# A change to a kernel

A Trainium2 kernel in raw Bass. Each change is traced through the code before it is run; then its result is given, and at the end why.

## The inputs

From the reference program:

~~~python
D_MODEL = 1024
BATCH = 1
SEQ = 1024
DEPTH = 2
N_META = 16
CHUNK = 64
Q_BLOCK = 128
MIX_WIDTH = D_MODEL
LRU_WIDTH = MIX_WIDTH // 2
LRU_BLOCKS = 8
LRU_BLOCK_DIM = LRU_WIDTH // LRU_BLOCKS
LRU_CONV = 4
LRU_C = 8.0
ATT_WIDTH = MIX_WIDTH - LRU_WIDTH
DIFF_HEADS = 4
DIFF_HEAD_DIM = ATT_WIDTH // (2 * DIFF_HEADS)
V_HEAD_DIM = 2 * DIFF_HEAD_DIM
ROPE_THETA = 10000.0
D_FF = 3 * D_MODEL
FFN_CONV = 3
NORM_EPS = 1e-6
SUBLN_EPS = 1e-5
IN_WIDTH = 2 * LRU_WIDTH + 3 * ATT_WIDTH
NEG_INF = -1e30
kernel_name = "hymba_rglru_diffattn_convffn"
_drawn_inputs = setup_inputs
def setup_inputs(seed: int = 0) -> dict:
    key = jax.random.key(seed)
    ks = jax.random.split(key, 26)
    f32 = jnp.float32
    L = DEPTH
    def nrm(k, shape, scale):
        return jax.random.normal(k, shape, f32) * scale
    def gain(k, shape):
        return 1.0 + 0.02 * jax.random.normal(k, shape, f32)
    u = jax.random.uniform(ks[13], (L, LRU_WIDTH), f32, 0.9, 0.999)
    s = u ** (1.0 / LRU_C)
    a_param = jnp.log(s) - jnp.log1p(-s)
    return {
        "x": nrm(ks[0], (BATCH, SEQ, D_MODEL), 1.0),
        "meta_tokens": nrm(ks[1], (N_META, D_MODEL), 1.0),
        "ln_mix_pre": gain(ks[2], (L, D_MODEL)),
        "ln_mix_post": gain(ks[3], (L, D_MODEL)),
        "ln_ffn_pre": gain(ks[4], (L, D_MODEL)),
        "ln_ffn_post": gain(ks[5], (L, D_MODEL)),
        "w_in": nrm(ks[6], (L, D_MODEL, IN_WIDTH), D_MODEL ** -0.5),
        "lru_conv_w": nrm(ks[7], (L, LRU_CONV, LRU_WIDTH), LRU_CONV ** -0.5),
        "lru_conv_b": nrm(ks[8], (L, LRU_WIDTH), 0.01),
        "lru_wa": nrm(ks[9], (L, LRU_BLOCKS, LRU_BLOCK_DIM, LRU_BLOCK_DIM), LRU_BLOCK_DIM ** -0.5),
        "lru_ba": nrm(ks[10], (L, LRU_BLOCKS, LRU_BLOCK_DIM), 0.01),
        "lru_wx": nrm(ks[11], (L, LRU_BLOCKS, LRU_BLOCK_DIM, LRU_BLOCK_DIM), LRU_BLOCK_DIM ** -0.5),
        "lru_bx": nrm(ks[12], (L, LRU_BLOCKS, LRU_BLOCK_DIM), 0.01),
        "lru_a_param": a_param,
        "lru_out_norm": gain(ks[14], (L, LRU_WIDTH)),
        "lam_q1": nrm(ks[15], (L, DIFF_HEAD_DIM), 0.1),
        "lam_k1": nrm(ks[16], (L, DIFF_HEAD_DIM), 0.1),
        "lam_q2": nrm(ks[17], (L, DIFF_HEAD_DIM), 0.1),
        "lam_k2": nrm(ks[18], (L, DIFF_HEAD_DIM), 0.1),
        "diff_subln": gain(ks[19], (L, V_HEAD_DIM)),
        "w_out": nrm(ks[20], (L, MIX_WIDTH, D_MODEL), MIX_WIDTH ** -0.5),
        "w_up": nrm(ks[21], (L, D_MODEL, 2 * D_FF), D_MODEL ** -0.5),
        "ffn_conv_w": nrm(ks[22], (L, FFN_CONV, D_FF), FFN_CONV ** -0.5),
        "ffn_conv_b": nrm(ks[23], (L, D_FF), 0.01),
        "w_down": nrm(ks[24], (L, D_FF, D_MODEL), D_FF ** -0.5),
    }
def setup_inputs(seed=0):
    import zlib
    import numpy as np
    out = dict(_drawn_inputs(seed))
    spreads = {}
    factors = {'ln_ffn_post': 3.368,
     'lru_ba': 28.223,
     'lru_bx': 8.0,
     'lru_out_norm': 10.381,
     'lam_q2': 2.746,
     'diff_subln': 13.201,
     'ffn_conv_b': 6.987}
    for name, (base, spread) in spreads.items():
        noise = np.random.default_rng([zlib.crc32(name.encode()), seed]).standard_normal(out[name].shape)
        drawn = base * np.exp(spread * noise) if base else spread * noise
        out[name] = __import__('jax').numpy.asarray(drawn.astype(out[name].dtype))
    for name, factor in factors.items():
        out[name] = (out[name] * factor).astype(out[name].dtype)
    return out
~~~

## The kernel

This version passes the check below. Parts that the changes do not touch are left out, as marked.

~~~python
import concourse.bass as bass
from concourse import mybir
from contextlib import ExitStack
F32 = mybir.dt.float32
F32R = mybir.dt.float32r
ACT = mybir.ActivationFunctionType
ALU = mybir.AluOpType
AX_X = mybir.AxisListType.X
P = 128
L, D, SEQ, META = 2, 1024, 1024, 16
DC = D // P
TOK = META + SEQ
NT, TW = 3, 348
T = NT * TW
LRU_CH, HEADS, DH = 4, 4, 64
# ... lines 16 to 19 left out
NQ = 9
# ... lines 21 to 23 left out
CONV_W, CONV_B, GATE_BA, GATE_BX, A_PAR, OUT_NORM, SUBLN, LAM = 32, 48, 52, 56, 60, 64, 68, 69
FCONV_W, FCONV_B = 128, 128 + 72
# ... lines 26 to 30 left out
    def inc(self, name):
        assert self.names[self.n % len(self.names)] == name, (name, self.names[self.n % len(self.names)])
        self.n += 1
        return self.sem, 1
    def at(self, name, k):
        return self.sem, k * len(self.names) + (2 * len(self.names) + self.names.index(name) + 1)
def trunk(nc, t, out):
    ctx = ExitStack()
    with ctx:
        base = (nc.sbuf_base + 63) // 64 * 64
        def at(name, off, shape, dt=F32):
            return nc.alloc_sbuf_tensor_at(name, [P, *shape], dt, offset=base + off)
# ... lines 43 to 46 left out
        RAW = [at(f"raw{i}", o + 4096 * i, [DC, P]) for i in range(2)]
        o += 8192
        SLOT = o
# ... lines 50 to 56 left out
        OT = [at(f"o_tok{i}", SLOT + 16384 + 15360 + 512 * i, [P]) for i in range(2)]
        o += 32768
        REG = o
# ... lines 60 to 75 left out
        OSQ = at("o_square", REG + 32320, [P])
# ... lines 77 to 93 left out
        SM = at("small", o, [64]); o += 256
        CST = at("cst", o, [8]); o += 64
# ... lines 96 to 107 left out
        EPS_D, EPS_S, ONE = CST[:, 0:1], CST[:, 1:2], CST[:, 2:3]
        every = []
        def steps(name, names):
            s = Steps(ctx.enter_context(nc.semaphore(name)), names)
            every.append((name.rsplit("_", 1)[1], s))
            return s
        def ahead(eng, which):
            for owner, s in every:
                if owner == which:
                    eng.sem_inc(s.sem, 2 * len(s.names))
# ... lines 118 to 127 left out
        past_pe, past_dve, past_po, past_act = sem("past_pe"), sem("past_dve"), sem("past_po"), sem("past_act")
# ... lines 129 to 135 left out
        def rounds(i):
            a0 = 5 if i == NQ - 2 else 7
            r = [range(0, min(3, i + 1)), range(3, min(a0, i + 1)), range(a0, i + 1)]
            return [list(b) for b in r if len(b)]
# ... lines 140 to 148 left out
        pj_pe = steps("proj_pe", [f"u{u}" for u in range(9)])
        pj_dve = steps("proj_dve", [f"{x}{u}" for u in range(9) for x in (("ev", "sn") if u < 6 else ("ev",))])
        pj_act = steps("proj_act", [f"z{u}_{j}" for u in range(6) for j in range(4)])
        pj_po = steps("proj_pool", [f"{x}{u}" for u in range(6) for x in ("cs", "ad")])
        qk_act, qk_dve = steps("qk_act", ["qh", "kh"]), steps("qk_dve", ["ql", "kl"])
        h_pe = ["s0a", "s0b", "vt"]
        h_act = ["p0", "vh", "q0", "vm"]
        h_dve = ["mx0", "nb0", "my0", "nc0", "vz", "vl", "vm", "r0", "u0", "x0", "z0"]
        for i in range(NQ):
            n, nr, more = i + 1, len(rounds(i)), i + 1 < NQ
            h_pe += [f"t{i}_0"] + ([f"t{i}_1"] if nr > 1 else [])
            h_act += [f"th{i}_0"] + ([f"th{i}_1"] if nr > 1 else [])
            h_dve += [f"tl{i}_0"] + ([f"tl{i}_1"] if nr > 1 else [])
            h_act += [f"oa{i - 1}"] if i else []
            if more:
                h_pe += [f"s{n}a"]
                h_act += [f"p{n}"]
                h_dve += [f"mx{n}", f"nb{n}"]
            h_dve += [f"ob{i - 1}"] if i else []
            if nr > 2:
# ... lines 169 to 188 stand in the diff
        tail_dve = steps("tail_dve", [f"l{c}" for c in range(DC)] + ["zero"])
        res_out, res_in = sem("stream_stored"), sem("stream_loaded")
        wo_pe = steps("wout_pe", ["m0", "m1"])
        wo_act = steps("wout_act", ["y0", "sq0", "y1", "sq1"])
        wo_dve = steps("wout_dve", ["ss0", "ss1"])
        def boundary(name):
# ... lines 195 to 197 left out
            for j in range(2):
                dd += ([f"res{j}"] if name == "f" else []) + [f"t{j}", f"hn{j}"]
                aa += [f"hh{j}", f"sq{j}"]
            dd += ["hl0", "ss0", "hl1", "ss1"]
            return (steps(name + "post_pe", ["stat"]), steps(name + "post_act", a), steps(name + "post_dve", d),
                    steps(name + "mix_dve", dd), steps(name + "mix_act", aa),
                    steps(name + "pre_pe", ["stat"]), steps(name + "pre_act", ["std"]),
                    steps(name + "pre_dve", ["rstd"]))
        Wb = boundary("w")
        Fb = boundary("f")
        up_pe = steps("up_pe", ["g0", "v0", "g1", "v1"])
        up_dve = steps("up_dve", [f"{x}{j}" for j in range(2) for x in ("pad", "ev", "c1", "c0", "gr", "f", "fl")])
        up_act = steps("up_act", [f"{x}{j}" for j in range(2) for x in ("c2", "ge", "fh")])
        dn_pe = steps("down_pe", [f"m{m}" for m in range(DC)])
        dn_dve = steps("down_dve", [f"a{m}" for m in range(DC)])
        ps_act = steps("postsq_act", [f"sq{m}" for m in range(DC)])
# ... lines 214 to 219 left out
        N_HEAD, N_WOUT, N_UP = 12, 24, 32
# ... lines 221 to 224 left out
        def _(sp):
            sp.wait_ge(rows_zero, 1)
            n = 0
            def rows(r0, src, count, tl=0):
                sp.dma_start(ROWS[r0:r0 + count, :, tl, :], src.rearrange("l (r p) -> r l p", p=P)).then_inc(rows_in, 16)
# ... lines 230 to 253 left out
            def load(dst, src, r, l, n, back):
                sp.wait_ge(*ready(n - back, l))
                sp.dma_start(dst, src).then_inc(raw_in[r], 16)
            w_in = t["w_in"].rearrange("l (k p) n -> l p k n", p=P)
            w_out = t["w_out"].rearrange("l (k p) n -> l p k n", p=P)
            w_up = t["w_up"].rearrange("l (k p) n -> l p k n", p=P)
            w_dn = t["w_down"].rearrange("l (g p) (m n) -> l g p m n", p=P, n=P)
            def sl(w, l, c0):
                return w[bass.ds(l, 1), :, :, bass.ds(c0, P)].rearrange("a p k n -> p (a k) n")
# ... lines 263 to 265 left out
            with sp.Fori(0, L) as l:
# ... lines 267 to 269 left out
                with sp.Fori(0, LRU_CH) as c:
                    load(RAW[0][:], sl(w_in, l, c * P), 0, l, c * 3, 2)
                    load(RAW[1][:], sl(w_in, l, c * P + 512), 1, l, c * 3 + 1, 2)
# ... lines 273 to 275 left out
                            src = t[nm].rearrange("l (c e) a b -> l c e a b", e=2)
                            src = src[bass.ds(l, 1), bass.ds(c, 1), e].rearrange("x y a b -> a (x y) b")
                            sp.dma_start(BD[64 * e:64 * e + 64, j:j + 1, 64 * e:64 * e + 64], src).then_inc(raw_in[2], 16)
                with sp.Fori(0, HEADS) as h:
                    load(RAW[0][:], sl(w_in, l, h * P + 1024), 0, l, h * 3 + N_HEAD, 1)
# ... lines 281 to 289 stand in the diff
                def up(g, n):
                    for j in range(G):
                        load(RAW[0][:], sl(w_up, l, g * 256 + P * j), 0, l, n + 2 * j, 2)
                        load(RAW[1][:], sl(w_up, l, g * 256 + (FF + P * j)), 1, l, n + (2 * j + 1), 2)
                def down(g, n):
                    for j in range(G):
                        load(RAW[j][:], dn(l, g * G + j), j, l, n + j, 2)
                up(0, N_UP)
                with sp.Fori(1, NG) as g:
# ... lines 299 to 301 left out
            ot = out[0].rearrange("(b p) d -> b p d", p=P)
            for b in range(8):
                sp.wait_ge(ep_act, 2 * b + 2)
                sp.dma_start(ot[b], OUTB[b % 2][:, :]).then_inc(out_done[b % 2], 16)
# ... lines 306 to 308 left out
        def _(po):
# ... lines 310 to 314 left out
            po.wait_ge(w_chain, 2)
# ... lines 316 to 319 left out
            def split(n, l, raw, hi, lo, gain):
# ... lines 321 to 325 left out
                nc.gpsimd.tensor_tensor(hi, raw, g, ALU.mult).then_inc(w_chain, 1)
                nc.gpsimd.tensor_tensor(raw, raw, g, ALU.mult).then_inc(w_chain, 1)
                po.wait_ge(w_chain, l * CH + n * 2 + (C0 + 2))
                nc.gpsimd.tensor_tensor(lo, raw, hi.bitcast(F32), ALU.subtract).then_inc(w_ready, 1)
            def piece(n, l, r, count, slot, gain):
                per = [52, 48, 4][r]
                step = 64 if r == 2 else 16
                po.wait_ge(raw_in[r], l * (per * step) + count * step + step)
                if r == 2:
                    split(n, l, BD[:], BDH[:], BDL[:], gain)
                else:
                    split(n, l, RAW[r][:], WH[slot][:], WL[slot][:], gain)
            ahead(po, "pool")
            po.wait_ge(start_dve, 1)
            po.wait_ge(start_pe, 1)
            for b in range(9):
                t0, rows = (0, META) if b == 0 else (META + P * (b - 1), P)
                po.wait_ge(x_dve, 2 * b + 1)
                nc.gpsimd.tensor_tensor(ACC[:, :, t0:t0 + rows], HH[:, :, t0:t0 + rows].bitcast(F32),
                                        HL[:, :, t0:t0 + rows].bitcast(F32), ALU.add).then_inc(x_po, 1)
            with po.Fori(0, L) as l:
                po.wait_ge(cur_ready, l + 1)
                po.wait_ge(*up_pe.at("v1", l * NG - 1))
                po.wait_ge(*dn_pe.at("m7", l * NG - 1))
                po.sem_inc(past_po, 1)
                with po.Fori(0, LRU_CH) as c:
                    k = l * LRU_CH + c
                    po.wait_ge(*lru_pe.at("x", k - 1))
                    piece(c * 3, l, 0, c, 0, MIX_PRE)
                    po.wait_ge(*lru_pe.at("g", k - 1))
                    piece(c * 3 + 1, l, 1, c, 1, MIX_PRE)
                    po.wait_ge(*lru_pe.at("i", k - 1))
                    piece(c * 3 + 2, l, 2, c, 2, None)
                po.wait_ge(*lru_pe.at("g", l * LRU_CH + 3))
                po.sem_inc(past_po, 1)
                def rope(u, k):
                    e, t_ = divmod(u, 3)
                    tl = slice(TW * t_, TW * t_ + TW)
                    po.wait_ge(*pj_dve.at(f"sn{u}", k))
                    nc.gpsimd.tensor_tensor(XYZ[:, 0, :], XYZ[:, 0, :], COS[:, tl], ALU.mult).then_inc(*pj_po.inc(f"cs{u}"))
                    po.wait_ge(*pj_po.at(f"cs{u}", k))
# ... lines 367 to 391 stand in the diff
                            if prev is not None and j == 0:
                                po.wait_ge(*up_pe.at(f"{nm}1", prev))
                            if j == 1:
                                po.wait_ge(*up_pe.at(f"{nm}0", l * NG + g))
                            piece(n + (2 * j + e), l, e, (c0, c1)[e] + j, e, FFN_PRE)
                def down(g, n, c0, c1):
                    po.wait_ge(*dn_pe.at("m7", l * NG + g - 1))
                    for j in range(G):
                        piece(n + j, l, j, (c0, c1)[j], 2 + j, None)
                po.wait_ge(*wo_pe.at("m1", l * 4 + 3))
                up(0, N_UP, 16, 12, None)
                with po.Fori(1, NG) as g:
# ... lines 404 to 407 left out
        def _(pe):
# ... lines 409 to 418 left out
            def project(ps, slot):
                return product(ps, WH[slot], WL[slot], *hs(slot))
# ... lines 421 to 433 left out
            pe.matmul(M7[:, 0:2 * L], ONES[:, :], SM[:, 0:2 * L], start=True, stop=True).then_inc(start_pe, 1)
# ... lines 435 to 446 left out
            with pe.Fori(0, L) as l:
                pe.wait_ge(*Fb[7].at("rstd", l - 1))
                pe.wait_ge(*s0_dve.at("rstd", 0))
                pe.sem_inc(past_pe, 1)
                with pe.Fori(0, LRU_CH) as c:
# ... lines 452 to 454 left out
                    project(A, 0).then_inc(*lru_pe.inc("x"))
                    pe.wait_ge(*ready(c * 3 + 1, l))
                    pe.wait_ge(*lru_act.at("i", k - 1))
                    project(B, 1).then_inc(*lru_pe.inc("g"))
# ... lines 459 to 476 left out
                def head(k, early, late):
                    def scores(i, mp):
# ... lines 479 to 482 left out
                        pe.wait_ge(*hd_act.at(f"{'pq'[mp]}{i - 1}", k) if i else hd_act.at(f"{'pq'[mp]}8", k - 1))
                        if i == 1 and mp == 0:
                            pe.wait_ge(*hd_dve.at("vl", k))
                        if i == 0 and mp == 0:
                            pe.wait_ge(*hd_dve.at("tl8_1", k - 1))
                        elif i == 8 and mp == 0:
                            pe.wait_ge(*hd_dve.at("tl7_1", k))
                        elif i == 8:
                            pe.wait_ge(*hd_dve.at("ob6", k))
# ... lines 492 to 503 left out
                                              start=False, stop=True)
                        m.then_inc(*hd_pe.inc(f"s{i}{'ab'[mp]}"))
                    def turn(i, r):
                        if r == 0:
                            pe.wait_ge(*hd_dve.at("z0" if i == 0 else f"x{i}", k))
# ... lines 509 to 525 stand in the diff
                    scores(0, 1)
                    pe.wait_ge(*pj_dve.at("ev8", k))
                    pe.wait_ge(*hd_act.at("oc8", k - 1))
                    for b in range(NQ):
                        t0 = META + P * (b - 1) if b else 0
                        m = pe.transpose(AF[:, 512 + (b - 1) * P:512 + b * P] if b else M7[:, 0:P], VN[:, t0:t0 + P],
                                         IDENT[:, 0:P])
                    m.then_inc(*hd_pe.inc("vt"))
                    for i in range(NQ):
                        turn(i, 0)
                        if len(rounds(i)) > 1:
                            turn(i, 1)
                        if i + 1 < NQ:
                            scores(i + 1, 0)
                        if len(rounds(i)) > 2:
                            turn(i, 2)
# ... lines 542 to 549 stand in the diff
                        else:
                            pe.wait_ge(*hd_act.at("q0", k))
                        if i == 7:
                            pe.wait_ge(*hd_act.at("q8", k))
                        o_ = B[:, 0, 0:2 * P]
                        for b in range(i + 1):
                            ph, pl = PTH[:, b, :], PTLB[:, b - 3, :] if b >= 3 else PTLA[:, b, :]
                            vv = VV[:, b, :, :].rearrange("p a b -> p (a b)")
                            pe.matmul(o_, ph, vv, start=(b == 0), stop=False)
# ... lines 559 to 564 stand in the diff
                        pe.wait_ge(*pj_dve.at(f"ev{u - 2}", l * 4))
                    unit(u, 0, l * 4, (M6, M7)[u % 2])
                pe.wait_ge(*lru_act.at("i", l * 4 + 3))
                pe.wait_ge(*lru_dve.at("ss", l * 4 + 3))
                stat(A, S[2]).then_inc(*ln_pe.inc("stat"))
                pe.wait_ge(*ln_act.at("std", l))
                pe.sem_inc(past_pe, 1)
                with pe.Fori(0, HEADS - 1) as h:
                    k = l * HEADS + h
                    def first_half(u):
                        pe.wait_ge(*(pj_dve.at(f"ev{u - 1}", k + 1) if u else pj_dve.at("ev8", k)))
                        unit(u, h + 1, k + 1, M6, range(0, DC // 2))
                    def second_half(u):
                        unit(u, h + 1, k + 1, M6, range(DC // 2, DC))
                    head(k, first_half, second_half)
                head(l * HEADS + 3, lambda i: None, lambda i: None)
                pe.wait_ge(*tail_dve.at("zero", l))
                pe.wait_ge(*hd_dve.at("ob8", l * 4 + 3))
                pe.sem_inc(past_pe, 1)
                with pe.Fori(0, DC // 2) as m_:
                    for j, ps in enumerate((A, B)):
                        pe.wait_ge(*ready(m_ * 2 + (N_WOUT + j), l))
                        pe.wait_ge(*wo_act.at(f"sq{j}", l * 4 + m_ - 1))
                        project(ps, j).then_inc(*wo_pe.inc(f"m{j}"))
# ... lines 589 to 593 left out
                def up(g, n, prev):
                    for j in range(G):
                        for e, ps in enumerate((A, B)):
# ... lines 597 to 604 left out
                            project(ps, e).then_inc(*up_pe.inc(f"{'gv'[e]}{j}"))
# ... lines 606 to 651 left out
        def _(ac):
            def act(dst, src, f, **kw):
                return nc.scalar.activation(dst, src, f, **kw)
# ... lines 655 to 659 left out
            act(SM[:, 8:8 + 2 * L], M7[:, 0:2 * L], ACT.Exp).then_inc(start_act, 1)
            ac.wait_ge(start_dve, 6)
            act(SM[:, 24:32], SM[:, 16:24], ACT.Exp, scale=-1.0).then_inc(start_act, 1)
            for b in range(9):
# ... lines 664 to 671 left out
                act(SQ8[:, :, 0:rows], src, ACT.Square).then_inc(x_act, 1)
            ac.wait_ge(*s0_pe.at("stat", 0))
            std(RSTD, A, D, EPS_D).then_inc(*s0_act.inc("std"))
            with ac.Fori(0, L) as l:
                with ac.Fori(0, LRU_CH) as c:
                    k = l * LRU_CH + c
                    ac.wait_ge(*lru_dve.at("xev", k))
                    act(XC[:, :], XPAD[:, 3:3 + T], ACT.Identity, scale=col(c + (CONV_W + 12)),
                        bias=col(c + CONV_B)).then_inc(*lru_act.inc("c3"))
# ... lines 681 to 685 left out
                    act(tt(RA[:, :]), AT, ACT.Sigmoid, bias=col(c + GATE_BA)).then_inc(*lru_act.inc("r"))
                    ac.wait_ge(*lru_pe.at("i", k))
                    act(tt(IB[:, :]), BT, ACT.Sigmoid, bias=col(c + GATE_BX)).then_inc(*lru_act.inc("i"))
                    ac.wait_ge(*lru_act.at("r", k))
                    ac.wait_ge(*lru_dve.at("ss", k - 1))
                    act(S[1][:, 0:T], RA[:, :], ACT.Tanh, scale=col(c + NEG_C)).then_inc(*lru_act.inc("t"))
                    ac.wait_ge(*lru_act.at("t", k))
                    act(RA[:, :], RA[:, :], ACT.Exp, scale=col(c + POS_C)).then_inc(*lru_act.inc("a"))
                    ac.wait_ge(*lru_dve.at("m2", k))
                    act(S[0][:, 0:T], S[0][:, 0:T], ACT.Sqrt).then_inc(*lru_act.inc("m"))
                def swap(u, k):
# ... lines 697 to 701 left out
                    for j in range(4):
                        a, b = 32 * j, 32 * (j ^ 1)
                        act(XYZ[a:a + 32, 2, :], XYZ[b:b + 32, 1, :], ACT.Copy).then_inc(*pj_act.inc(f"z{u}_{j}"))
# ... lines 705 to 709 left out
                def head(row, k, swaps, last):
                    def exp(i, mp):
                        keys, c0 = META + P * i, columns(i)[0]
                        ps, dst = (AF, BFL)[mp], (S[i % 2], S[2])[mp]
                        ac.wait_ge(*hd_dve.at(f"{('nb', 'nc')[mp]}{i}", k))
                        if mp == 1 and i >= 1:
                            ac.wait_ge(*hd_dve.at(f"x{i - 1}", k))
                        if mp == 0 and i >= 2:
                            ac.wait_ge(*hd_pe.at(f"t{i - 2}_{len(rounds(i - 2)) - 1}", k))
                        act(dst[:, 0:keys], ps[:, c0:c0 + keys], ACT.Exp, scale=DH ** -0.5, bias=SM[:, 34 + mp:35 + mp],
                            accum_out=SM[:, 36 + mp + 2 * (i % 2):37 + mp + 2 * (i % 2)]
                            ).then_inc(*hd_act.inc(f"{'pq'[mp]}{i}"))
                    def turned(i, r):
                        ac.wait_ge(*hd_pe.at(f"t{i}_{r}", k))
                        if i >= 1 and r == 0:
                            ac.wait_ge(*hd_pe.at(f"pv{i - 1}", k))
                        b, ps = rounds(i)[r], (M7, A[:, 0, :], M7)[r]
                        act(PTH[:, b[0]:b[0] + len(b), :], ps[:, 0:len(b) * P].rearrange("p (a b) -> p a b", b=P),
                            ACT.Copy).then_inc(*hd_act.inc(f"th{i}_{r}"))
                    def out_hi(i):
                        ac.wait_ge(*hd_pe.at(f"pv{i}", k))
# ... lines 731 to 743 stand in the diff
                        act(ACC[:, bass.ds(row, 1), q0:q0 + qn].rearrange("p a b -> p (a b)"), M7[:, 3 * P:3 * P + qn],
                            ACT.Copy, scale=col(HEAD_GAIN)).then_inc(*hd_act.inc(f"oc{i}"))
                    exp(0, 0)
                    ac.wait_ge(*hd_pe.at("vt", k))
                    ac.wait_ge(*hd_pe.at("pv8", k - 1))
                    act(VV[:, 1:NQ, 0, :], AF[:, 512:512 + 8 * P].rearrange("p (a b) -> p a b", b=P),
                        ACT.Copy).then_inc(*hd_act.inc("vh"))
                    exp(0, 1)
                    ac.wait_ge(*hd_dve.at("vz", k))
                    act(VV[0:META, 0, 0, :], M7[0:META, 0:P], ACT.Copy).then_inc(*hd_act.inc("vm"))
                    for i in range(NQ):
                        n, nr, more = i + 1, len(rounds(i)), i + 1 < NQ
                        turned(i, 0)
                        if nr > 1:
                            turned(i, 1)
                        if i:
                            out_hi(i - 1)
                        if more:
                            exp(n, 0)
# ... lines 763 to 776 stand in the diff
                    swap(u, l * 4)
                split_qk(l * 4)
                ac.wait_ge(*ln_pe.at("stat", l))
                std(S[1], A, 512, EPS_D).then_inc(*ln_act.inc("std"))
                with ac.Fori(0, HEADS - 1) as h:
                    k = l * HEADS + h
                    def swaps(i):
                        if 1 <= i <= 6:
                            swap(i - 1, k + 1)
                        elif i == 8:
                            split_qk(k + 1)
                    head(h + 4, k, swaps, lambda: None)
                def split_chunk(c):
                    ac.wait_ge(*pj_pe.at("u8", l * 4 + 3))
                    if c >= 4:
                        ac.wait_ge(*hd_act.at("oc8", l * 4 + c - 4))
                    act(HH[:, c, :], ACC[:, c, :], ACT.Copy).then_inc(*tail_act.inc(f"h{c}"))
                head(7, l * HEADS + 3, lambda i: split_chunk(i - 1) if 1 <= i <= 7 else None, lambda: split_chunk(7))
                with ac.Fori(0, DC // 2) as m:
                    for j, ps in enumerate((AT, BT)):
                        kk = l * 4 + m
                        ac.wait_ge(*wo_pe.at(f"m{j}", kk))
# ... lines 799 to 801 left out
                        act(tt(S[j][:, 0:T]), ps, ACT.Square).then_inc(*wo_act.inc(f"sq{j}"))
                def mix(Bd, r2):
                    ac.wait_ge(*Bd[0].at("stat", l))
                    std(r2, A, D, EPS_D).then_inc(*Bd[1].inc("std"))
                    with ac.Fori(0, 4) as c2:
                        kk = l * 4 + c2
                        for j in range(2):
# ... lines 809 to 811 left out
                            ac.sem_inc(past_act, 1)
                            act(HH[:, cc, :].rearrange("p a b -> p (a b)"), new, ACT.Copy).then_inc(*Bd[4].inc(f"hh{j}"))
                            ac.wait_ge(*Bd[3].at(f"ss{j}", kk - 1))
                            ac.sem_inc(past_act, 1)
                            act(S[j][:, 0:T], new, ACT.Square).then_inc(*Bd[4].inc(f"sq{j}"))
# ... lines 817 to 819 left out
                def gate(g, fs):
                    kk = l * NG + g
                    for j in range(G):
                        ac.wait_ge(*up_dve.at(f"ev{j}", kk))
                        act(S[1][:, 0:T], S[0][:, 2:2 + T], ACT.Identity, scale=col(g * 2 + (FCONV_W + 48 + j)),
                            bias=col(g * 2 + (FCONV_B + j))).then_inc(*up_act.inc(f"c2{j}"))
# ... lines 826 to 830 left out
                with ac.Fori(0, NG // 2) as g2:
                    gate(g2 * 2, 0)
                    gate(g2 * 2 + 1, 2)
                for m in range(DC):
# ... lines 835 to 837 left out
                    act(Lb[m % 2][:, :], ACC[:, m, :], ACT.Square).then_inc(*ps_act.inc(f"sq{m}"))
# ... lines 839 to 846 left out
        def _(dv):
            v = nc.vector
            ahead(dv, "dve")
            def flat(ap):
                return ap.rearrange("p a b -> p (a b)")
            v.memset(CST[:, 0:1], 1e-6)
            v.memset(CST[:, 1:2], 1e-5)
            v.memset(CST[:, 3:6], 0.0)
            v.memset(CST[:, 2:3], 1.0).then_inc(start_dve, 1)
            v.memset(HH[:, :, TOK:T].bitcast(F32), 0.0)
            v.memset(HL[:, :, TOK:T].bitcast(F32), 0.0)
            v.memset(S[3][:, TOK:T], 0.0)
            v.memset(ACC[:, :, TOK:T], 0.0)
            dv.wait_ge(start_pe, 1)
            v.tensor_copy(PAR[:, :, :], M6[:, :].rearrange("p (l n) -> p l n", l=L)).then_inc(start_dve, 1)
            dv.wait_ge(start_dve, 2)
            v.tensor_tensor(SM[:, 0:2 * L].rearrange("p (l n) -> p l n", l=L), PAR[:, :, LAM:LAM + 2],
                            PAR[:, :, LAM + 2:LAM + 4], ALU.mult).then_inc(start_dve, 1)
            v.tensor_scalar(SM[:, 16:24].rearrange("p (l n) -> p l n", l=L), PAR[:, :, A_PAR:A_PAR + 4], -1.0, None,
                            ALU.mult).then_inc(start_dve, 1)
            dv.wait_ge(start_dve, 4)
            am = SM[:, 32:40]
            v.tensor_scalar(am.rearrange("p (l n) -> p l n", l=L), PAR[:, :, A_PAR:A_PAR + 4], 0.0, None,
                            ALU.min).then_inc(start_dve, 1)
            v.tensor_tensor(SM[:, 16:24].rearrange("p (l n) -> p l n", l=L), PAR[:, :, A_PAR:A_PAR + 4],
                            SM[:, 16:24].rearrange("p (l n) -> p l n", l=L), ALU.max).then_inc(start_dve, 1)
# ... lines 873 to 878 left out
            e, w, w2, p = SM[:, 24:32], SM[:, 40:48], SM[:, 48:56], SM[:, 56:64]
            link(v.tensor_scalar(w, e, 2.0, None, ALU.add))
# ... lines 881 to 899 left out
            for b in range(9):
# ... lines 901 to 907 left out
                v.tensor_reduce(S[3][:, t0:t0 + rows], SQ8[:, :, 0:rows].rearrange("p c t -> p t c"), AX_X,
                                ALU.add).then_inc(x_dve, 1)
# ... lines 910 to 913 left out
            with dv.Fori(0, L) as l:
# ... lines 915 to 920 left out
                dv.sem_inc(past_dve, 1)
                with dv.Fori(0, LRU_CH) as c:
# ... lines 923 to 927 left out
                    v.tensor_tensor(tt(XPAD[:, 3:3 + T]), AT, tt(R), ALU.mult).then_inc(*lru_dve.inc("xev"))
                    dv.wait_ge(*lru_act.at("c3", k))
                    for j, nm in ((2, "c2"), (1, "c1"), (0, "c0")):
                        D_({2: "xev", 1: "c2", 0: "c1"}[j])
                        v.scalar_tensor_tensor(out=XC[:, :], in0=XPAD[:, j:j + T], scalar=col(c + (CONV_W + 4 * j)),
                                               in1=XC[:, :], op0=ALU.mult, op1=ALU.add).then_inc(*lru_dve.inc(nm))
# ... lines 934 to 936 left out
                    v.tensor_tensor(tt(GG[:, :]), BT, tt(R), ALU.mult).then_inc(*lru_dve.inc("gev"))
                    dv.wait_ge(*lru_act.at("i", k))
                    v.tensor_tensor(IB[:, :], IB[:, :], XC[:, :], ALU.mult).then_inc(*lru_dve.inc("ix"))
                    dv.wait_ge(*lru_act.at("t", k))
                    s0, s1 = S[0][:, 0:T], S[1][:, 0:T]
                    v.tensor_scalar(s0, s1, 1.0, None, ALU.add).then_inc(*lru_dve.inc("d"))
# ... lines 943 to 945 left out
                    v.scalar_tensor_tensor(out=s0, in0=s1, scalar=2.0, in1=s0, op0=ALU.mult,
                                           op1=ALU.mult).then_inc(*lru_dve.inc("m2"))
                    dv.wait_ge(*lru_act.at("m", k))
                    D_("ix")
                    v.tensor_tensor(IB[:, :], IB[:, :], s0, ALU.mult).then_inc(*lru_dve.inc("b"))
                    D_("b")
                    v.tensor_tensor_scan(s1, RA[:, :], IB[:, :], 0.0, ALU.mult, ALU.add).then_inc(*lru_dve.inc("scan"))
                    D_("scan")
                    y = flat(ACC[:, bass.ds(c, 1), :])
                    v.tensor_tensor(y, s1, GG[:, :], ALU.mult).then_inc(*lru_dve.inc("y"))
                    D_("y")
                    v.tensor_tensor(s0, y, y, ALU.mult).then_inc(*lru_dve.inc("sq"))
                    D_("sq")
                    v.tensor_tensor(S[2][:, 0:T], S[2][:, 0:T], s0, ALU.add).then_inc(*lru_dve.inc("ss"))
                def unit(u, k):
                    e, t_ = divmod(u, 3)
                    tl = slice(TW * t_, TW * t_ + TW)
# ... lines 963 to 970 left out
                    v.tensor_tensor(dst, ps[:, 0:TW], RSTD[:, tl], ALU.mult).then_inc(*pj_dve.inc(f"ev{u}"))
                    if u < 6:
                        dv.wait_ge(*pj_dve.at(f"ev{u}", k))
                        v.tensor_tensor(XYZ[:, 1, :], XYZ[:, 0, :], SIN[:, tl], ALU.mult).then_inc(*pj_dve.inc(f"sn{u}"))
# ... lines 975 to 981 left out
                def head(k, units):
                    D_ = lambda nm: dv.wait_ge(*hd_dve.at(nm, k))
                    def maximum(i, mp):
# ... lines 985 to 987 left out
                        v.tensor_reduce(SM[:, 32 + mp:33 + mp], (AF, BFL)[mp][:, c0:c0 + keys], AX_X,
                                        ALU.max).then_inc(*hd_dve.inc(f"{mx}{i}"))
                        D_(f"{mx}{i}")
                        v.tensor_scalar(SM[:, 34 + mp:35 + mp], SM[:, 32 + mp:33 + mp], -(DH ** -0.5), None,
                                        ALU.mult).then_inc(*hd_dve.inc(f"{nb}{i}"))
                    def combine(i):
# ... lines 994 to 996 left out
                        dv.wait_ge(*hd_act.at(f"q{i}", k))
                        v.reciprocal(SM[:, rs:rs + 2], SM[:, sm:sm + 2]).then_inc(*hd_dve.inc(f"r{i}"))
                        D_(f"r{i}")
                        v.scalar_tensor_tensor(out=SM[:, 44:45], in0=SM[:, sm:sm + 1], scalar=col(NEG_LAM),
                                               in1=SM[:, rs + 1:rs + 2], op0=ALU.mult, op1=ALU.mult
                                               ).then_inc(*hd_dve.inc(f"u{i}"))
                        D_(f"u{i}")
                        v.scalar_tensor_tensor(out=p1, in0=p2, scalar=SM[:, 44:45], in1=p1, op0=ALU.mult,
                                               op1=ALU.add).then_inc(*hd_dve.inc(f"x{i}"))
                    def turned(i, r):
                        dv.wait_ge(*hd_act.at(f"th{i}_{r}", k))
                        b, ps = rounds(i)[r], (M7, A[:, 0, :], M7)[r]
                        b0, nb = b[0], len(b)
                        dst = PTLB[:, b0 - 3:b0 - 3 + nb, :] if b0 >= 3 else PTLA[:, b0:b0 + nb, :]
                        v.tensor_tensor(dst, ps[:, 0:nb * P].rearrange("p (a b) -> p a b", b=P),
                                        PTH[:, b0:b0 + nb, :].bitcast(F32), ALU.subtract).then_inc(*hd_dve.inc(f"tl{i}_{r}"))
                    def out_lo(i):
                        dv.wait_ge(*hd_act.at(f"oa{i}", k))
                        rs = 40 + 2 * (i % 2)
                        v.scalar_tensor_tensor(out=OT[i % 2][:, :], in0=B[:, 0, P:2 * P], scalar=SM[:, rs:rs + 1],
# ... lines 1017 to 1024 stand in the diff
                    dv.wait_ge(*hd_pe.at("pv8", k - 1))
                    v.memset(VV[:, 0, :, :].bitcast(F32), 0.0).then_inc(*hd_dve.inc("vz"))
                    dv.wait_ge(*hd_act.at("vh", k))
                    v.tensor_tensor(VV[:, 1:NQ, 1, :], AF[:, 512:512 + 8 * P].rearrange("p (a b) -> p a b", b=P),
                                    VV[:, 1:NQ, 0, :].bitcast(F32), ALU.subtract).then_inc(*hd_dve.inc("vl"))
                    D_("vz")
                    dv.wait_ge(*hd_act.at("vm", k))
                    v.tensor_tensor(VV[0:META, 0, 1, :], M7[0:META, 0:P], VV[0:META, 0, 0, :].bitcast(F32),
                                    ALU.subtract).then_inc(*hd_dve.inc("vm"))
                    combine(0)
                    v.memset(S[0][:, META:P], 0.0).then_inc(*hd_dve.inc("z0"))
                    for i in range(NQ):
                        n, nr, more = i + 1, len(rounds(i)), i + 1 < NQ
                        turned(i, 0)
                        if nr > 1:
                            turned(i, 1)
                        if more:
                            maximum(n, 0)
                        if i:
                            out_lo(i - 1)
                        if nr > 2:
# ... lines 1046 to 1057 stand in the diff
                s3 = S[1][:, 0:T]
                v.reciprocal(s3, s3).then_inc(*ln_dve.inc("rstd"))
                dv.wait_ge(*ln_dve.at("rstd", l))
                for c in range(LRU_CH):
                    v.scalar_tensor_tensor(out=ACC[:, c, :], in0=ACC[:, c, :], scalar=col(OUT_NORM + c), in1=s3,
                                           op0=ALU.mult, op1=ALU.mult).then_inc(*ln_dve.inc(f"y{c}"))
                with dv.Fori(0, HEADS - 1) as h:
                    k = l * HEADS + h
# ... lines 1066 to 1074 left out
                head(l * HEADS + 3, lambda i: split_chunk(i - 1) if 1 <= i <= 7 else None)
                split_chunk(7)
                v.memset(S[2][:, 0:T], 0.0).then_inc(*tail_dve.inc("zero"))
                with dv.Fori(0, DC // 2) as m:
                    for j in range(2):
                        kk = l * 4 + m
                        dv.wait_ge(*wo_act.at(f"sq{j}", kk))
                        dv.wait_ge(*(wo_dve.at("ss1", kk - 1) if j == 0 else wo_dve.at("ss0", kk)))
                        v.tensor_tensor(S[2][:, 0:T], S[2][:, 0:T], S[j][:, 0:T], ALU.add).then_inc(*wo_dve.inc(f"ss{j}"))
                def mix(Bd, r2, ss, gain, ffn):
# ... lines 1085 to 1088 left out
                    dv.sem_inc(past_dve, 1)
                    with dv.Fori(0, 4) as c2:
# ... lines 1091 to 1093 left out
                        for j in range(2):
                            a = flat(ACC[:, ch[j], :])
                            if ffn:
                                res = S[2 + j][:, 0:T]
                                v.tensor_tensor(res, flat(HH[:, ch[j], :]).bitcast(F32), flat(HL[:, ch[j], :]).bitcast(F32),
                                                ALU.add).then_inc(*Bd[3].inc(f"res{j}"))
                            else:
                                res = flat(HRES[:, ch[j], :])
                            v.scalar_tensor_tensor(out=a, in0=a, scalar=col(c2 * 2 + (gain + j)), in1=r2, op0=ALU.mult,
                                                   op1=ALU.mult).then_inc(*Bd[3].inc(f"t{j}"))
                            M_(f"t{j}")
                            v.tensor_tensor(a, a, res, ALU.add).then_inc(*Bd[3].inc(f"hn{j}"))
                        for j in range(2):
# ... lines 1107 to 1109 left out
                            dv.wait_ge(*Bd[4].at(f"sq{j}", kk))
                            M_(*(("ss1", kk - 1) if j == 0 else ("ss0",)))
                            v.tensor_tensor(ss, ss, S[j][:, 0:T], ALU.add).then_inc(*Bd[3].inc(f"ss{j}"))
# ... lines 1113 to 1117 left out
                def up(g, fs):
# ... lines 1119 to 1121 left out
                    for j in range(G):
                        v.memset(S[0][:, 0:2], 0.0).then_inc(*up_dve.inc(f"pad{j}"))
                        dv.wait_ge(*up_pe.at(f"g{j}", kk))
                        v.tensor_tensor(tt(S[0][:, 2:2 + T]), AT, tt(R), ALU.mult).then_inc(*up_dve.inc(f"ev{j}"))
                        dv.wait_ge(*up_act.at(f"c2{j}", kk))
                        D_(f"ev{j}")
                        for q, nm, prev in ((1, "c1", "ev"), (0, "c0", "c1")):
                            D_(f"{prev}{j}")
                            v.scalar_tensor_tensor(out=s1, in0=S[0][:, q:q + T], scalar=col(g * 2 + (FCONV_W + 24 * q + j)),
                                                   in1=s1, op0=ALU.mult, op1=ALU.add).then_inc(*up_dve.inc(f"{nm}{j}"))
                        dv.wait_ge(*up_act.at(f"ge{j}", kk))
                        v.tensor_tensor(s2, s2, R, ALU.mult).then_inc(*up_dve.inc(f"gr{j}"))
                        D_(f"gr{j}")
                        dv.wait_ge(*up_pe.at(f"v{j}", kk))
                        v.tensor_tensor(tt(s3), tt(s2), BT, ALU.mult).then_inc(*up_dve.inc(f"f{j}"))
# ... lines 1137 to 1139 left out
                def down(g, first=False):
                    kk = l * NG + g
                    for m in range(DC):
# ... lines 1143 to 1146 left out
                        else:
                            dv.wait_ge(*dn_dve.at(f"a{m}", kk - 1))
                            v.tensor_tensor(a, a, ps, ALU.add).then_inc(*dn_dve.inc(f"a{m}"))
# ... lines 1150 to 1160 left out
                for m in range(DC + 1):
                    if m < DC:
# ... lines 1163 to 1165 left out
                        v.tensor_tensor(a, a, (AT, BT)[m % 2], ALU.add).then_inc(*dn_dve.inc(f"a{m}"))
                    if m >= 1:
                        dv.wait_ge(*ps_act.at(f"sq{m - 1}", l))
                        dv.wait_ge(*ps_dve.at("zero" if m == 1 else f"ss{m - 2}", l))
                        v.tensor_tensor(ssl, ssl, Lb[(m - 1) % 2][:, :], ALU.add).then_inc(*ps_dve.inc(f"ss{m - 1}"))
# ... lines 1171 to 1195 left out
~~~

## The check

Each version is built for the chip and then run in the instruction-level simulator with its race detector on. The run must end, and the outputs must be finite and agree with the reference within bounds. A version can fail by a data race, a semaphore race, a deadlock, NaN or inf, wrong values, a read of memory that it has not written, or a refusal by the build. The simulator fills memory that was never written with NaN and refuses most reads of bytes that still belong to an earlier tile.

## Change 1, to the kernel above

~~~diff
--- before.py
+++ after.py
@@ -169,20 +169,21 @@
                 h_pe += [f"t{i}_2"]
                 h_act += [f"th{i}_2"]
                 h_dve += [f"tl{i}_2"]
-            h_act += [f"sq{i - 1}", f"ln{i - 1}", f"rn{i - 1}"] if i else []
+            h_act += [f"sq{i - 1}"] if i else []
             if more:
                 h_pe += [f"s{n}b"]
                 h_act += [f"q{n}"]
                 h_dve += [f"my{n}", f"nc{n}"]
-            if i:
-                h_pe += [f"ot{i - 1}"]
-                h_act += [f"oc{i - 1}"]
-                h_dve += [f"sc{i - 1}"]
+            if i >= 2:
+                h_pe += [f"ot{i - 2}"]
+                h_act += [f"oc{i - 2}"]
+                h_dve += [f"sc{i - 2}"]
             h_pe += [f"pv{i}"]
             h_dve += [f"r{n}", f"u{n}", f"x{n}"] if more else []
-        h_pe += ["ot8"]
-        h_act += ["oa8", "sq8", "ln8", "rn8", "oc8"]
-        h_dve += ["ob8", "sc8"]
+        h_pe += ["ot7", "ot8"]
+        h_act += ["oa8", "sq8", "oc7", "oc8"]
+        h_dve += ["ob8", "sc7", "sc8"]
+        hd_po = steps("head_pool", [f"rn{i}" for i in range(NQ)])
         hd_pe, hd_dve, hd_act = steps("head_pe", h_pe), steps("head_dve", h_dve), steps("head_act", h_act)
         LAST_TL = [f"tl{i}_{len(rounds(i)) - 1}" for i in range(NQ)]
         tail_act = steps("tail_act", [f"h{c}" for c in range(DC)])
@@ -281,9 +282,9 @@
                     load(RAW[1][:], sl(w_in, l, h * P + 1536), 1, l, h * 3 + (N_HEAD + 1), 3)
                     load(RAW[0][:], sl(w_in, l, h * P + 2048), 0, l, h * 3 + (N_HEAD + 2), 2)
                 load(RAW[0][:], sl(w_out, l, 0), 0, l, N_WOUT, 1)
+                load(RAW[1][:], sl(w_out, l, P), 1, l, N_WOUT + 1, 2)
                 sp.wait_ge(*tail_dve.at("zero", l))
                 sp.dma_start(HRES[:, :, :], t["stream"].rearrange("p (c t) -> p c t", t=T)).then_inc(res_in, 16)
-                load(RAW[1][:], sl(w_out, l, P), 1, l, N_WOUT + 1, 2)
                 with sp.Fori(1, DC // 2) as m:
                     for j in range(2):
                         load(RAW[j][:], sl(w_out, l, m * 256 + P * j), j, l, m * 2 + (N_WOUT + j), 2)
@@ -367,25 +368,44 @@
                     po.wait_ge(*pj_act.at(f"z{u}_3", k))
                     po.wait_ge(*qk_dve.at("kl", k - 1))
                     nc.gpsimd.tensor_tensor(QKN[:, e, tl], XYZ[:, 0, :], XYZ[:, 2, :], ALU.add).then_inc(*pj_po.inc(f"ad{u}"))
-                def project(h, k):
+                def piece_qk(h, k):
                     po.wait_ge(*pj_pe.at("u8", k - 1))
                     piece(h * 3 + N_HEAD, l, 0, h * 2 + 4, 0, MIX_PRE)
                     po.wait_ge(*pj_pe.at("u5", k - 1))
                     piece(h * 3 + (N_HEAD + 1), l, 1, h + 4, 1, MIX_PRE)
-                    for u in range(3):
-                        rope(u, k)
+                def piece_v(h, k):
                     po.wait_ge(*pj_pe.at("u2", k))
                     piece(h * 3 + (N_HEAD + 2), l, 0, h * 2 + 5, 0, MIX_PRE)
-                    for u in range(3, 6):
-                        rope(u, k)
-                with po.Fori(0, HEADS) as h:
-                    project(h, l * HEADS + h)
+                def norm(i, k):
+                    po.wait_ge(*hd_act.at(f"sq{i}", k))
+                    e = i % 2
+                    nc.gpsimd.tensor_scalar(SM[:, 48 + e:49 + e], SM[:, 46 + e:47 + e], P * 1e-5, -0.5, ALU.add,
+                                            ALU.pow).then_inc(*hd_po.inc(f"rn{i}"))
+                def piece_out(m, j):
+                    po.wait_ge(*wo_pe.at(f"m{j}", l * 4 + m - 1))
+                    piece(m * 2 + (N_WOUT + j), l, j, m + (12 if j == 0 else 8), j, None)
+                piece_qk(0, l * HEADS)
+                for u in range(6):
+                    rope(u, l * HEADS)
+                    if u == 2:
+                        piece_v(0, l * HEADS)
+                with po.Fori(0, HEADS - 1) as h:
+                    k = l * HEADS + h
+                    piece_qk(h + 1, k + 1)
+                    for i in range(NQ):
+                        if i < 6:
+                            rope(i, k + 1)
+                        if i == 3:
+                            piece_v(h + 1, k + 1)
+                        norm(i, k)
                 po.wait_ge(*pj_pe.at("u8", l * HEADS + 3))
-                po.sem_inc(past_po, 1)
-                with po.Fori(0, DC // 2) as m:
+                for i in range(NQ):
+                    norm(i, l * HEADS + 3)
+                    if i in (2, 4):
+                        piece_out(0, i // 2 - 1)
+                with po.Fori(1, DC // 2) as m:
                     for j in range(2):
-                        po.wait_ge(*wo_pe.at(f"m{j}", l * 4 + m - 1))
-                        piece(m * 2 + (N_WOUT + j), l, j, m + (12 if j == 0 else 8), j, None)
+                        piece_out(m, j)
                 def up(g, n, c0, c1, prev):
                     for j in range(G):
                         for e, nm in enumerate(("g", "v")):
@@ -509,17 +529,20 @@
                         ps = (M7, A[:, 0, :], M7)[r]
                         if r == 2:
                             pe.wait_ge(*hd_dve.at(f"tl{i}_0", k))
-                        elif r == 0 and i >= 2:
-                            pe.wait_ge(*hd_act.at(f"oc{i - 2}", k))
+                        elif r == 0 and i >= 3:
+                            pe.wait_ge(*hd_act.at(f"oc{i - 3}", k))
                         elif r == 0:
-                            pe.wait_ge(*hd_dve.at(LAST_TL[0] if i else "vm", k))
+                            pe.wait_ge(*hd_dve.at(LAST_TL[i - 1] if i else "vm", k))
                         for n, b in enumerate(rounds(i)[r]):
                             t0 = META + P * (b - 1) if b else 0
                             m = pe.transpose(ps[:, n * P:(n + 1) * P], S[i % 2][:, t0:t0 + P], IDENT[:, 0:P])
                         m.then_inc(*hd_pe.inc(f"t{i}_{r}"))
                     def turn_out(i):
                         pe.wait_ge(*hd_dve.at(f"sc{i}", k))
-                        pe.wait_ge(*hd_dve.at(LAST_TL[min(i + 1, 8)] if len(rounds(min(i + 1, 8))) != 2 else f"tl{i + 1}_0", k))
+                        if i < 7:
+                            pe.wait_ge(*hd_dve.at(f"tl{i + 2}_{2 if len(rounds(i + 2)) > 2 else 0}", k))
+                        else:
+                            pe.wait_ge(*hd_act.at(f"oc{i - 1}", k))
                         pe.transpose(M7[:, 3 * P:4 * P], OT[i % 2][:, :], IDENT[:, 0:P]).then_inc(*hd_pe.inc(f"ot{i}"))
                     scores(0, 0)
                     pe.wait_ge(*hd_dve.at("ob8", k - 1))
@@ -542,8 +565,8 @@
                         if i + 1 < NQ:
                             scores(i + 1, 1)
                         early(i)
-                        if i:
-                            turn_out(i - 1)
+                        if i >= 2:
+                            turn_out(i - 2)
                         pe.wait_ge(*hd_dve.at(LAST_TL[i], k))
                         if i:
                             pe.wait_ge(*hd_dve.at(f"ob{i - 1}", k))
@@ -559,6 +582,7 @@
                             m = pe.matmul(o_, pl, vv, start=False, stop=(b == i))
                         m.then_inc(*hd_pe.inc(f"pv{i}"))
                         late(i)
+                    turn_out(7)
                     turn_out(8)
                 for u in range(9):
                     if u >= 2:
@@ -731,13 +755,10 @@
                         ac.wait_ge(*(hd_pe.at(f"ot{i - 2}", k) if i >= 2 else hd_pe.at("ot8", k - 1)))
                         rs = 40 + 2 * (i % 2)
                         act(OT[i % 2][:, :], B[:, 0, 0:P], ACT.Copy, scale=SM[:, rs:rs + 1]).then_inc(*hd_act.inc(f"oa{i}"))
-                    def out_rstd(i):
+                    def out_square(i):
                         ac.wait_ge(*hd_dve.at(f"ob{i}", k))
-                        act(OSQ[:, :], OT[i % 2][:, :], ACT.Square, accum_out=SM[:, 46:47]).then_inc(*hd_act.inc(f"sq{i}"))
-                        ac.wait_ge(*hd_act.at(f"sq{i}", k))
-                        act(SM[:, 47:48], SM[:, 46:47], ACT.Ln, scale=1.0 / P, bias=EPS_S).then_inc(*hd_act.inc(f"ln{i}"))
-                        ac.wait_ge(*hd_act.at(f"ln{i}", k))
-                        act(SM[:, 48:49], SM[:, 47:48], ACT.Exp, scale=-0.5).then_inc(*hd_act.inc(f"rn{i}"))
+                        act(OSQ[:, :], OT[i % 2][:, :], ACT.Square, accum_out=SM[:, 46 + i % 2:47 + i % 2]
+                            ).then_inc(*hd_act.inc(f"sq{i}"))
                     def out(i):
                         ac.wait_ge(*hd_pe.at(f"ot{i}", k))
                         q0, qn = (0, META) if i == 0 else (META + P * (i - 1), P)
@@ -763,14 +784,15 @@
                         if nr > 2:
                             turned(i, 2)
                         if i:
-                            out_rstd(i - 1)
+                            out_square(i - 1)
                         if more:
                             exp(n, 1)
-                        if i:
-                            out(i - 1)
+                        if i >= 2:
+                            out(i - 2)
                         swaps(i)
                     out_hi(8)
-                    out_rstd(8)
+                    out_square(8)
+                    out(7)
                     out(8)
                     last()
                 for u in range(6):
@@ -1017,8 +1039,9 @@
                                                in1=OT[i % 2][:, :], op0=ALU.mult, op1=ALU.add
                                                ).then_inc(*hd_dve.inc(f"ob{i}"))
                     def out_norm(i):
-                        dv.wait_ge(*hd_act.at(f"rn{i}", k))
-                        v.tensor_scalar(OT[i % 2][:, :], OT[i % 2][:, :], SM[:, 48:49], None,
+                        e = i % 2
+                        dv.wait_ge(*hd_po.at(f"rn{i}", k))
+                        v.tensor_scalar(OT[e][:, :], OT[e][:, :], SM[:, 48 + e:49 + e], float(P) ** 0.5, ALU.mult,
                                         ALU.mult).then_inc(*hd_dve.inc(f"sc{i}"))
                     maximum(0, 0)
                     maximum(0, 1)
@@ -1046,12 +1069,13 @@
                             turned(i, 2)
                         if more:
                             maximum(n, 1)
-                        if i:
-                            out_norm(i - 1)
+                        if i >= 2:
+                            out_norm(i - 2)
                         if more:
                             combine(n)
                         units(i)
                     out_lo(8)
+                    out_norm(7)
                     out_norm(8)
                 split_qk(l * 4)
                 dv.wait_ge(*ln_act.at("std", l))
~~~

### Trace

1. The hunks in order:
- Name lists: `ln`, `rn` leave `h_act`; `ot`, `oc`, `sc` shift to `i - 2`, with 7 and 8 in the tails; `hd_po` is new, with `rn0..rn8`.
- SP: the RAW[1] load for `N_WOUT + 1` moves ahead of the HRES load.
- Pool: `project` becomes `piece_qk`, `piece_v`, `rope`, interleaved with `norm`; one `past_po` increment goes; `piece_out(0, j)` sits between norms of the last head.
- PE: the waits of `turn` on M7 and of `turn_out` change; `turn_out` is one iteration later.
- ACT: `out_square` accumulates into SM 46/47; Ln and Exp go; `out` is later.
- DVE: `out_norm` reads SM 48/49, times sqrt(P), one iteration later.

2. Name order against `inc`'s assertion.
- DVE, i=3: `tl3_0, tl3_1, mx4, nb4, ob2, my4, nc4, sc1, r4, u4, x4`. Code: turned, turned, maximum(4,0), out_lo(2), maximum(4,1), out_norm(1), combine(4). Equal. Tail `ob8, sc7, sc8` equals the three calls.
- ACT, i=7: `th7_0, th7_1, oa6, p8, th7_2, sq6, q8, oc5`, equal to the code. Tail `oa8, sq8, oc7, oc8` equals out_hi(8), out_square(8), out(7), out(8).
- PE, i=8: `t8_0, t8_1, t8_2, ot6, pv8`, then `ot7, ot8`. Equal.
- Pool: `rn0..rn8` traced once in the Fori and once after it; `cs/ad` 0..5 likewise twice. Name "head_pool" splits to "pool", so `ahead(po, "pool")` adds 18 to it, and `at(rn0, 0)` is 19. The first real increment makes 19. Closed.

3. M7, the bank shared by transposes, by their readers and by the output transpose. Rounds: i≤2 one, i=3..6 two, i=7 blocks 0-2, 3-4, 5-7, i=8 blocks 0-2, 3-6, 7-8. Does any write overtake a reader?
- i=0: `turn` waits `vm`; `vt` before it waited `oc8` of k-1.
- i=1: waits `tl0_0`. i=2: waits `LAST_TL[1]` = `tl1_0`. No output transpose has run yet.
- i=2, `turn_out(0)`: waits `sc0` and `tl2_0`; each `tl` waits its `th`, so the ACT read is done too.
- i=3: `turn(3,0)` waits `oc0`, which waits `ot0`, which waited `tl2_0`. Both classes of reader are finished.
- i=7: `turn(7,0)` waits `oc4`; `turn(7,2)` waits `tl7_0`; `turn_out(5)` waits `tl7_2`.
- i=8: `turn(8,0)` waits `oc5`; `turn_out(6)` waits `tl8_2`.
- Tail: `turn_out(7)` waits `oc6`, `turn_out(8)` waits `oc7`.
- In mid loop `ot{i-2}` follows `oc{i-3}`, waited in `turn(i,0)` of that iteration.
Every M7 write has its closing wait. The Trainium skill's PSUM page makes any two engines on one bank and quadrant a collision even in disjoint columns; these waits cover whole instructions, so none coincide.

4. A bank 0, round 1, has no visible wait in `turn`. Could `turn(4,1)` overwrite what `tl3_1` reads? PE waits `LAST_TL[3]` = `tl3_1` before `pv3`, so it is closed without the altered waits.

5. OT[i % 2] with the longer lifetime. `oa2` writes OT[0] after `ot0`; ACT issues it in iteration 3, and PE issues `ot0` in iteration 2 before `pv2`. `oa0` of the next head waits `ot8`, and `ot7` is lower on the same counter. The order oa, ob, sq, rn, sc, ot is chained by waits each time. `sc0` writes in place after `rn0`, which waited `sq0`, the last reader.

6. SM columns. `sq{i}` writes 46+e; `rn{i}` reads it and writes 48+e; `sc{i}` reads that. Can `sq2` overwrite 46 before `rn0` has read? `sq2` waits `ob2` (DVE iteration 3), past `sc0` (DVE iteration 2), which waited `rn0`. `rn2` overwrites 48 after `sq2`, hence after `sc0`. Tail: `sq8` waits `ob8`, past `sc6`. Next head: `sq0` waits `ob0`, past `sc8`. Columns 40-43 and 44 are separate; `w2` at 48..55 is startup use only. OSQ write after write: `sq{i+1}` waits `ob{i+1}`, which waited `oa{i+1}`, later on ACT's counter than `sq{i}`. Closed.

7. Arithmetic: Pool gives (sum + 128e-5)^-0.5; DVE multiplies by 128^0.5. The product is (sum/128 + 1e-5)^-0.5, equal to the old Ln/Exp form. Operands are fp32 in SBUF, legal memory for Pool. Whether the builder takes `pow` on Pool the Trainium skill does not say; nothing printed refuses it.

8. Deadlock with Pool now in the head's chain. Head k, Pool order: piece_qk, rope0, norm0, rope1, norm1, ..., rope3, piece_v, norm3.
- `rn0` is needed by `sc0` in DVE iteration 2. It needs `rope(0)`, thus `z0_3` from ACT iteration 1, and `sq0` from ACT iteration 1. ACT iteration 1 has no `out`.
- Middle: `rn3` is needed in DVE iteration 5. It needs `z3_3` from ACT iteration 4, after `oc2`, after `ot2` in PE iteration 4, after `sc2`, after `rn2`, which needs `z2_3` from ACT iteration 3. Indices fall strictly.
- `piece_v` waits `u2` of k+1, finished after PE iteration 2; unit 6 uses it in iteration 6.
- DVE's `units` lines are left out. PE's `first_half(u)` waits `ev{u-1}`, so unit u-1 must be evaluated by iteration u; with unit i or unit i-1 in DVE iteration i, the chain above still descends.
- ACT's `split_qk(k+1)` at i=8 needs `ad5`, on Pool after `norm(4)`, long free.
- End: `norm(8)` needs `sq8`, after `ob8`, after `oa8`, after `pv8`; none needs a later head. Then `piece_qk` for k+2 waits `u8` of k+1, also produced in head k.

9. Last head. Pool waits `u8`, so slots 0 and 1 have no reader left. `norm` 0..2, piece_out(0,0) with i=2, norms 3, 4, piece_out(0,1) with i=4. Piece numbers 24, 25 follow 23; RAW counts 12 and 8 follow 11 and 7. With the old SP order RAW[1] would wait `zero`, which follows `sc8` and `rn8`, behind this piece: a cycle. The moved load waits only piece 23 and removes it. It overwrites RAW[1] last read by piece 22. HRES still waits `zero`, after `sc8`, so OSQ's last use is over. Slots 0 and 1 were already live beside OT in earlier heads, where next-head pieces fill them.

10. Removed `past_po` increment: does a wait count it? No printed line waits on `past_po`; the other printed uses only follow waits. The `u8` wait now stands before real instructions. Some lines are left out, so only the printed text supports this.

11. Weighing: no fault is found. The riskiest new access is the output transpose into M7 beside delayed readers, closed by `tl{i + 2}_...` in `turn_out` and `oc{i - 3}` in `turn`. Next is Pool's part in the head chain, closed by descending indices and the moved RAW[1] load. Residual doubt lies in `pow` on Pool and the unseen unit lines. The forecast is a pass.

Verdict before the run: it passes the check (chance of passing: 86 in 100).

### Result

The version was refused by the build.

~~~text
AssertionError: tensor_scalar on nc.gpsimd: op0=add and op1=pow must each be one of bypass, add, subtract, mult, max, min, is_equal, is_gt, is_ge, is_le, is_lt, the Pool engine's TENSOR_SCALAR op set (neuron-cc: NCC_IXCG966 "Instruction engine check failed (Pool)"; a bit-vector op pair is a Vector-engine-only form there, NCC_IBIR766). not_equal and the bit-vector ops run on nc.vector.tensor_scalar; divide, pow, mod and abs_max on neither engine's tensor_scalar
  line 1217, in kernel: trunk(nc, t, out)
  line 309, in trunk: @block.gpsimd
  line 400, in _: norm(i, k)
  line 382, in norm: nc.gpsimd.tensor_scalar(SM[:, 48 + e:49 + e], SM[:, 46 + e:47 + e], P * 1e-5, -0.5, ALU.add,
~~~

## Trying a fix

The message refuses `nc.gpsimd.tensor_scalar` in `norm(i, k)`: `op0=add` is in the Pool set, `op1=pow` is not. Change 1 set this off when it replaced the ACT `Ln` and `Exp` by the single power (sum + `P * 1e-5`)^-0.5. Moving that line to DVE would not help, since the message puts `pow` on neither engine's `tensor_scalar`; no other printed line uses it. A repair must supply the inverse root by another operation. The earlier `Ln` (scale 1/P, bias `EPS_S`) and `Exp` (scale -0.5) do so on ACT, with a wait between each pair. They yield the whole rstd, so the factor `float(P) ** 0.5` on DVE must go. The alternating columns, later `sc`/`ot`/`oc`, Pool interleaving and moved load can stay.

~~~diff
--- before.py
+++ after.py
@@ -170,5 +170,5 @@
                 h_act += [f"th{i}_2"]
                 h_dve += [f"tl{i}_2"]
-            h_act += [f"sq{i - 1}"] if i else []
+            h_act += [f"sq{i - 1}", f"ln{i - 1}", f"rn{i - 1}"] if i else []
             if more:
                 h_pe += [f"s{n}b"]
@@ -182,7 +182,6 @@
             h_dve += [f"r{n}", f"u{n}", f"x{n}"] if more else []
         h_pe += ["ot7", "ot8"]
-        h_act += ["oa8", "sq8", "oc7", "oc8"]
+        h_act += ["oa8", "sq8", "ln8", "rn8", "oc7", "oc8"]
         h_dve += ["ob8", "sc7", "sc8"]
-        hd_po = steps("head_pool", [f"rn{i}" for i in range(NQ)])
         hd_pe, hd_dve, hd_act = steps("head_pe", h_pe), steps("head_dve", h_dve), steps("head_act", h_act)
         LAST_TL = [f"tl{i}_{len(rounds(i)) - 1}" for i in range(NQ)]
@@ -377,9 +376,4 @@
                     po.wait_ge(*pj_pe.at("u2", k))
                     piece(h * 3 + (N_HEAD + 2), l, 0, h * 2 + 5, 0, MIX_PRE)
-                def norm(i, k):
-                    po.wait_ge(*hd_act.at(f"sq{i}", k))
-                    e = i % 2
-                    nc.gpsimd.tensor_scalar(SM[:, 48 + e:49 + e], SM[:, 46 + e:47 + e], P * 1e-5, -0.5, ALU.add,
-                                            ALU.pow).then_inc(*hd_po.inc(f"rn{i}"))
                 def piece_out(m, j):
                     po.wait_ge(*wo_pe.at(f"m{j}", l * 4 + m - 1))
@@ -398,10 +392,7 @@
                         if i == 3:
                             piece_v(h + 1, k + 1)
-                        norm(i, k)
                 po.wait_ge(*pj_pe.at("u8", l * HEADS + 3))
-                for i in range(NQ):
-                    norm(i, l * HEADS + 3)
-                    if i in (2, 4):
-                        piece_out(0, i // 2 - 1)
+                for j in range(2):
+                    piece_out(0, j)
                 with po.Fori(1, DC // 2) as m:
                     for j in range(2):
@@ -758,6 +749,12 @@
                     def out_square(i):
                         ac.wait_ge(*hd_dve.at(f"ob{i}", k))
-                        act(OSQ[:, :], OT[i % 2][:, :], ACT.Square, accum_out=SM[:, 46 + i % 2:47 + i % 2]
+                        e = i % 2
+                        act(OSQ[:, :], OT[e][:, :], ACT.Square, accum_out=SM[:, 46 + e:47 + e]
                             ).then_inc(*hd_act.inc(f"sq{i}"))
+                        ac.wait_ge(*hd_act.at(f"sq{i}", k))
+                        act(SM[:, 46 + e:47 + e], SM[:, 46 + e:47 + e], ACT.Ln, scale=1.0 / P,
+                            bias=EPS_S).then_inc(*hd_act.inc(f"ln{i}"))
+                        ac.wait_ge(*hd_act.at(f"ln{i}", k))
+                        act(SM[:, 48 + e:49 + e], SM[:, 46 + e:47 + e], ACT.Exp, scale=-0.5).then_inc(*hd_act.inc(f"rn{i}"))
                     def out(i):
                         ac.wait_ge(*hd_pe.at(f"ot{i}", k))
@@ -1041,6 +1038,6 @@
                     def out_norm(i):
                         e = i % 2
-                        dv.wait_ge(*hd_po.at(f"rn{i}", k))
-                        v.tensor_scalar(OT[e][:, :], OT[e][:, :], SM[:, 48 + e:49 + e], float(P) ** 0.5, ALU.mult,
+                        dv.wait_ge(*hd_act.at(f"rn{i}", k))
+                        v.tensor_scalar(OT[e][:, :], OT[e][:, :], SM[:, 48 + e:49 + e], None,
                                         ALU.mult).then_inc(*hd_dve.inc(f"sc{i}"))
                     maximum(0, 0)
~~~

No `pow` remains, and the ACT names run `sq`, `ln`, `rn` as the code does. `sq{i+2}` waits `ob{i+2}`, which follows `sc{i}` and so `rn{i}`; both columns are free again by then. `sc{i-2}` in DVE iteration i needs `rn{i-2}` from ACT iteration i-1, so no cycle opens. Pool no longer waits on the head's squares; `u8` still guards slots 0 and 1. Left-out unit lines and blocks the build had not reached remain the risk. Chance of passing: 84 in 100.

The patched version passed the check.

The run confirms that the patched version builds and agrees with the reference; it was not run on a chip. The refused instruction is gone, so the fault is cured. Given up is the move of the rstd to Pool: ACT again issues `Ln` and `Exp`. The Pool interleaving, which the try said can stay, stays only in part: `rope` and `piece_v` keep their order, but `norm` is gone and both `piece_out(0, j)` calls stand together after the `u8` wait. "A repair must supply the inverse root by another operation" is too strong: the message refuses `pow` in `tensor_scalar`, not in every instruction form. The hunks were not tested singly.

## Why change 1 failed

The build checks each op of a Pool `tensor_scalar` against a list of accepted ALU ops, and `pow` is not in that list. This assertion, not the operands, their memory or the order of events, decides the case, and it fires while the instruction is traced. Before the change no printed line used that op: ACT formed the inverse root with two activation functions, and the printed Pool arithmetic was `tensor_tensor` alone.

On a chip. The build refuses this version, so no program exists and nothing reaches a chip.

The trace in hindsight. The sentence in step 7, "nothing printed refuses it", was true, but the lack of a printed refusal was then taken as permission. Step 11 kept `pow` only as residual doubt, and its "no fault is found" and its forecast of a pass were wrong. The printed kernel gave a warning short of proof. Every printed Pool arithmetic instruction there is a `tensor_tensor` with `ALU.mult`, `ALU.subtract` or `ALU.add`, and no printed line on any engine uses `ALU.pow`. The changed line brought to Pool an instruction form and an op that no printed line there uses, and deserved more weight than any ordering question.

The arithmetic in step 7 is right: 128^0.5 times (sum + 128e-5)^-0.5 equals (sum/128 + 1e-5)^-0.5. The M7 and OT orders of steps 3 and 5 are not contradicted by the patched version, which keeps the waits of `turn`, `turn_out` and `out_hi` and passed; there `rn` is again on ACT. The patched version does not show the `hd_po` count in step 2 or Pool's `norm` in the head chain in step 8, because the patch takes `norm` out.

To carry over. When a change moves arithmetic to another engine or gives an instruction a new ALU op, check the pair of instruction and ALU op against that engine's accepted set before tracing any order: by the message `tensor_scalar` takes `pow` neither on Pool nor on the Vector engine, and a pair that no line of a passing kernel uses is a risk of its own.
